# A change to a kernel

A Trainium2 kernel in raw Bass. Each change is traced through the code before it is run; then its result is given, and at the end why.

## The inputs

From the reference program:

~~~python
D_MODEL = 1024
BATCH = 1
SEQ = 1024
DEPTH = 1
CHUNK = 64
ATTN_HEAD_DIM = 64
ATTN_HEADS = (D_MODEL // 2) // ATTN_HEAD_DIM
ATTN_WIDTH = ATTN_HEADS * ATTN_HEAD_DIM
LEFT_CHUNKS = 8
BAND_CHUNKS = LEFT_CHUNKS + 1
REL_CLIP = 128
DN_HEAD_DIM = 128
DN_HEADS = (D_MODEL - ATTN_WIDTH) // DN_HEAD_DIM
DN_WIDTH = DN_HEADS * DN_HEAD_DIM
CONV_K = 4
FFN_HIDDEN = -(-8 * D_MODEL // (3 * 256)) * 256
IN_COLS = 3 * ATTN_WIDTH + 4 * DN_WIDTH + 2 * DN_HEADS
EPS = 1e-6
kernel_name = 'hymba_chunked_attn_gated_deltanet_block'
_drawn_inputs = setup_inputs
def setup_inputs(seed: int = 0) -> dict:
    key = jax.random.key(seed)
    ks = jax.random.split(key, 17)
    f32 = jnp.float32
    def nrm(k, shape, scale):
        return jax.random.normal(k, shape, f32) * scale
    def gain(k, n):
        return 1.0 + 0.01 * jax.random.normal(k, (DEPTH, n), f32)
    x = jax.random.normal(ks[0], (BATCH, SEQ, D_MODEL), f32)
    dt = jnp.exp(jax.random.uniform(ks[9], (DEPTH, DN_HEADS), f32, math.log(1e-3), math.log(1e-1)))
    return {
        'x': x,
        'norm_mix_g': gain(ks[1], D_MODEL),
        'w_in': nrm(ks[2], (DEPTH, D_MODEL, IN_COLS), D_MODEL ** -0.5),
        'attn_q_norm_g': gain(ks[3], ATTN_HEAD_DIM),
        'attn_k_norm_g': gain(ks[4], ATTN_HEAD_DIM),
        'rel_bias': nrm(ks[5], (DEPTH, 2 * REL_CLIP + 1, ATTN_HEADS), 0.1),
        'attn_out_norm_g': gain(ks[6], ATTN_WIDTH),
        'conv_w': nrm(ks[7], (DEPTH, CONV_K, 3 * DN_WIDTH), CONV_K ** -0.5),
        'a_log': jnp.log(jax.random.uniform(ks[8], (DEPTH, DN_HEADS), f32, 1.0, 16.0)),
        'dt_bias': dt + jnp.log(-jnp.expm1(-dt)),
        'dn_out_norm_g': gain(ks[10], DN_HEAD_DIM),
        'w_out': nrm(ks[11], (DEPTH, D_MODEL, D_MODEL), D_MODEL ** -0.5),
        'norm_ffn_g': gain(ks[12], D_MODEL),
        'w_gate': nrm(ks[13], (DEPTH, D_MODEL, FFN_HIDDEN), D_MODEL ** -0.5),
        'w_up': nrm(ks[14], (DEPTH, D_MODEL, FFN_HIDDEN), D_MODEL ** -0.5),
        'w_down': nrm(ks[15], (DEPTH, FFN_HIDDEN, D_MODEL), FFN_HIDDEN ** -0.5),
    }
def setup_inputs(seed=0):
    import zlib
    import numpy as np
    out = dict(_drawn_inputs(seed))
    spreads = {}
    factors = {'norm_mix_g': 4.31,
     'attn_q_norm_g': 7.999,
     'attn_k_norm_g': 8.0,
     'attn_out_norm_g': 64.0,
     'dn_out_norm_g': 31.357,
     'norm_ffn_g': 34.616,
     'rel_bias': 8.0}
    for name, (base, spread) in spreads.items():
        noise = np.random.default_rng([zlib.crc32(name.encode()), seed]).standard_normal(out[name].shape)
        drawn = base * np.exp(spread * noise) if base else spread * noise
        out[name] = __import__('jax').numpy.asarray(drawn.astype(out[name].dtype))
    for name, factor in factors.items():
        out[name] = (out[name] * factor).astype(out[name].dtype)
    return out
~~~

## The kernel

This version passes the check below. Parts that the changes do not touch are left out, as marked.

~~~python
from contextlib import ExitStack
import numpy as np
import concourse.bass as bass
from concourse import mybir
F32 = mybir.dt.float32
F32R = mybir.dt.float32r
ACT = mybir.ActivationFunctionType
ALU = mybir.AluOpType
ds = bass.ds
P = 128
T = 1024
D = 1024
NT = T // P
KT = D // P
HALF = 512
CHUNK = 64
DHA = 64
NHA = 8
# ... lines 19 to 26 left out
NF = FFN // P
# ... lines 28 to 31 left out
Q0, K0, V0, DQ0, DK0, DV0, Z0, NPROJ = 0, 4, 8, 12, 16, 20, 24, 28
U_GATES, U_TILE = 0, 1
U_OUT = U_TILE + NPROJ
N_UNITS = U_OUT + KT
# ... lines 36 to 39 left out
NPF = NF // 2
GATE, UP = 0, 1
ORDER = (1, 5, 7, 6, 2, 3, 4)
FIRST_PAIR = ((0, 1), (1, 1), (0, 2), (1, 2), (0, 5), (1, 5), (0, 7), (1, 7), (0, 6), (1, 6), (0, 3), (1, 3), (0, 4), (1, 4))
# ... lines 44 to 51 stand in the diff
DOWN_RAW_AT = {1: 0, 2: 2, 3: 3}
DOWN_ORDER = (1, 6, 2, 5, 7, 3, 4)
# ... lines 54 to 59 stand in the diff
             {"v_sum": 1, "u_sum": 2, "h11": 3, "c12": 4, "c22": 5, "h12": 6, "h22": 7, "c21": 8, "h21": 9,
              "sum_1": 10, "sum_3": 11, "sum_2": 12, "sum_4": 13})
# ... lines 62 to 64 left out
def dve_count(u, step, p):
    return len(DVE_STEPS[u]) * p + (DVE_STEPS if p else DVE_STEPS_0)[u][step]
S_DVE = {name: n + 1 for n, name in enumerate((
# ... lines 68 to 73 left out
def ge(eng, sem, value):
    if isinstance(value, int) and value <= 0:
        return
    eng.wait_ge(sem, value)
def at(t, per=1, plus=0):
    i, off = t
    return off * per + plus if i is None else i * (2 * per) + (off * per + plus)
def wait_apart(eng, sem, value, passed):
    if isinstance(value, int):
        ge(eng, sem, value)
    else:
# ... lines 85 to 91 stand in the diff
        def sem(name):
            return ctx.enter_context(nc.semaphore(name))
# ... lines 94 to 99 left out
        gq_col = sb("gq_col", [P, 1])
        gk_col = sb("gk_col", [P, 1])
# ... lines 102 to 117 left out
        def overlapped(*layouts):
            got = []
            for layout in layouts:
                with ExitStack() as stack:
                    got.append([sb(n, s, d, stack) for n, s, d in layout])
            return got
# ... lines 124 to 130 left out
        RAW, RAWG = raw_l[0], rawg_l[0]
        (split_l, hb_l) = overlapped([("SPLIT", [P, 2, 2, D], F32R)], [("HB", [P, 8, HALF], F32)])
        ctx.enter_context(nc.sbuf_tensor("region_split", [P, 4 * D], F32))
        SPLIT, HB = split_l[0], hb_l[0]
# ... lines 135 to 142 left out
        with ExitStack() as stack:
            HT = sb("HT", [P, 2, KT, T], F32R, stack)
# ... lines 145 to 151 stand in the diff
        DG, DB, KS, EX, DD, BR, PP, WT, VNEW, OSQ, ORS, STATE, NL, KB, VBD, IN, QD, KD, UT, TT = dna
# ... lines 153 to 165 stand in the diff
        PROJ = proj_l[0]
        LO, X2, HI, gain_ffn_bc, FXN, FJUNK = late_l
# ... lines 168 to 176 stand in the diff
        JUNK = PROJ[:, 16, :]
        EXT = PROJ[:, 15, :]
        ones, ones_pair = PROJ[:, 14, 0:P], PROJ[:, 14, P:2 * P]
# ... lines 180 to 182 left out
        ps = ctx.enter_context(nc.psum_tensor("ps", [P, 8, HALF], F32))
# ... lines 184 to 191 left out
        raw_in = [sem("raw_in0"), sem("raw_in1")]
        hi_done, split_done, unit_used = sem("hi_done"), sem("split_done"), sem("unit_used")
        nrm = {w: {n: sem(f"norm_{w}_{n}") for n in
# ... lines 195 to 199 left out
        def bank_pair(slot, base=0):
            b = base + 2 * slot
            return ps[:, b:b + 2, :]
        def unit_dma(sp, j, slot):
            sp.dma_start(RAW[:, slot, :], units[j, :, :] if isinstance(j, int)
                         else units[ds(j, 1), :, :].rearrange("u p n -> (u p) n")).then_inc(raw_in[slot], 16)
        def unit_split(pool, slot, turn, used, j, dst=None):
# ... lines 207 to 242 left out
        def columns_unit(pe, slot, bank, right, first=0, end=T):
# ... lines 244 to 254 left out
        def row_products(pe, bank, left, unit, first=True, last=True):
# ... lines 256 to 268 left out
        G = {n: sem("gate_" + n) for n in ("in", "act", "dve", "cum")}
        S = {n: sem("dn_" + n) for n in
             ("diag", "ks", "rows", "ex", "br", "exl", "sub", "pre", "dec", "qd", "gram", "in", "db", "nl", "turned",
              "kb", "kd", "vb", "u_masked", "u_first", "u_turned", "t_first", "wt_mm", "wt",
              "new_mm", "new", "out_mm", "kv_mm", "st", "osq", "osum", "oln", "ors", "of", "mixed")}
# ... lines 274 to 283 stand in the diff
            nt = min(qb + 1, BAND)
            return qb, s, nt, qb + 1 - nt
        def heads(bank):
# ... lines 287 to 299 left out
        def proj_banks(j):
            return PROJ[:, ds(j, 1), :].rearrange("p a (b c) -> p (a b) c", c=HALF)
        def out_bank(t):
            return 2 * t if t < 4 else 2 * (t % 2)
# ... lines 304 to 310 stand in the diff
                        ("s32", 0), ("add", 7), ("scale", 7)]
# ... lines 312 to 316 left out
        with nc.Block() as block:
            def down_load(sp, q):
                x, p = DOWN[q]
                i = DOWN_ORDER[x]
                s = q % RAWS
                if q >= RAWS:
# ... lines 323 to 336 stand in the diff
                    sp.dma_start(XIN[:, m, :], x[m * P:(m + 1) * P, :]).then_inc(x_in[m], 16)
                    if m == 1:
                        unit_dma(sp, 0, 0)
                    if m == 3:
                        unit_dma(sp, 1, 1)
                for half in range(2):
                    sp.dma_start(gq_col[half * 64:(half + 1) * 64, :], gain_q).then_inc(small_in, 16)
                    sp.dma_start(gk_col[half * 64:(half + 1) * 64, :], gain_k).then_inc(small_in, 16)
                sp.dma_start(gdn_col[:, :], gain_dn).then_inc(small_in, 16)
                sp.dma_start(gain_att_col[:, :], gain_att).then_inc(small_in, 16)
# ... lines 347 to 356 stand in the diff
                sp.wait_ge(S["qd"], NT)
# ... lines 358 to 360 left out
                for j in range(2 * ((U_OUT + 3) // 2), N_UNITS):
# ... lines 362 to 368 stand in the diff
                        F["kept_a" if t < 4 else "kept_b" if t < 6 else "raw_d_free"], 16)
# ... lines 370 to 394 stand in the diff
                        for t in range(NT):
                            sp.dma_start((XRA if t < 4 else XRB)[:, t % 4, :], kept[t * P:(t + 1) * P, :]).then_inc(R["x_in"], 16)
                    down_load(sp, q)
# ... lines 398 to 407 left out
            def dn_pool(pool, t):
# ... lines 409 to 427 left out
                pool.tensor_tensor(UT[:, p, :, :], NL[:, p, :, :], over_heads(level_mask[:, 0, :]),
                                   ALU.mult).then_inc(S["u_masked"], 1)
                pool.wait_ge(S["u_masked"], at(t, 1, 1))
                pool.tensor_tensor(UT[:, p, :, :], UT[:, p, :, :], over_heads(ident[:, :]),
                                   ALU.add).then_inc(S["u_first"], 1)
                wait_apart(pool, S["out_mm"], at(t, 1, 1), passed_pool)
# ... lines 434 to 461 stand in the diff
            def down_b(q, part):
                s = q % SLOTS
                return S324[:, s // 4, part, s % 4, :]
# ... lines 465 to 471 left out
            def _(pool):
# ... lines 473 to 525 left out
                for k in range(2, KT):
# ... lines 527 to 532 left out
                    if k == 4:
# ... lines 534 to 565 stand in the diff
                                       ALU.subtract).then_inc(R["b_lo"], 1)
# ... lines 567 to 658 left out
            def s1_act(act, m):
                act.wait_ge(F["s_dve"], S_DVE[f"s1_{m}"])
                act.activation(HI[:, 0:4, m * P:(m + 1) * P], X2[:, m - 4, HALF:T].rearrange("p (k c) -> p k c", c=P),
                               ACT.Copy).then_inc(F["s_act"], 1)
            def s_act(act, k, two):
                act.wait_ge(F["s_dve"], S_DVE[f"s{(3, 2, 4)[k]}_{two}"])
# ... lines 665 to 678 stand in the diff
                if i == 1:
                    act.wait_ge(F["prod"], n + 1)
                    if p:
                        act.wait_ge(B[u]["dve"], dve_count(u, "c21", p - 1))
                    act.activation((UV0, UV1)[u][:, 0, :], bank, ACT.Copy).then_inc(B[u]["act"], 1)
                if i == 5:
                    act.wait_ge(F["prod"], n + 1)
                    if p:
                        act.wait_ge(B[u]["dve"], dve_count(u, "c22", p - 1))
# ... lines 688 to 703 stand in the diff
                product_act(act, n)
            def down_act(act, q):
                x, p = DOWN[q]
                if q >= SLOTS:
# ... lines 708 to 714 stand in the diff
                act.activation(down_b(q, 0), RAB[:, q % RAWS, 1, :], ACT.Copy).then_inc(R["hi"], 1)
            def block_passed(eng, q):
                x, p = DOWN[q]
                if p == NPF - 1:
                    eng.wait_ge(R["done"], 4 * (x + 1))
# ... lines 720 to 726 left out
            def _(act):
# ... lines 728 to 772 left out
                def dn_qk_tile(t):
                    conv_tile(act, t, proj_tile(at(t)), lambda: side_scale(act, back(t, 1), back(t, 5), 1))
# ... lines 775 to 784 stand in the diff
                                   scale=taps[:, j - DQ0, CONV - 1:CONV]).then_inc(conv_first, 1)
                    if j == DV0:
                        side_scale(act, (None, DV0 - 1), (None, DV0 - 5), 1)
# ... lines 788 to 854 left out
                for step, m in FFN_NORM_ACT:
# ... lines 856 to 864 left out
                    else:
                        weight_cast(act, m)
# ... lines 867 to 885 stand in the diff
                down_act(act, 0)
                step_act(act, NPROD - 3)
# ... lines 888 to 912 left out
            def conv_taps(dve, t):
                dve.wait_ge(conv_first, at(t, 1, 1 - DQ0))
                for d in range(1, CONV):
                    y = PROJ[:, ds(at(t), 1), d:T].rearrange("p a c -> p (a c)")
                    if d > 1:
                        dve.wait_ge(conv_tap, at(t, 2, d - 1 - 2 * DQ0))
                    dve.scalar_tensor_tensor(
# ... lines 920 to 925 stand in the diff
                ge(dve, S["in"], at(t))
                dve.tensor_tensor(DD[:, :, :], heads(4), over_cols(tile_cols(gcum, at(t))),
                                  ALU.subtract).then_inc(S["sub"], 1)
# ... lines 929 to 1003 left out
            def part_dve(dve, m):
                dve.wait_ge(nrm["ffn"]["hi"], m + 1)
                bank = ps[:, 5 + 2 * (m % 2), :]
                dve.tensor_tensor(X2[:, m - 4, HALF:T], bank, X2[:, m - 4, 0:HALF], ALU.add).then_inc(F["s_dve"], 1)
# ... lines 1008 to 1021 left out
                dve.tensor_tensor(w, a_part(0, 0, two), w, ALU.subtract).then_inc(F["s_dve"], 1)
                dve.wait_ge(F["s_dve"], S_DVE[f"s3half_{two}"])
                dve.tensor_tensor(w, w, a_part(1, 0, two), ALU.add).then_inc(F["s_dve"], 1)
# ... lines 1025 to 1027 left out
                dve.tensor_tensor(w, w, a_part(0, 0, two), ALU.subtract).then_inc(F["s_dve"], 1)
                dve.wait_ge(F["s_dve"], S_DVE[f"s2half_{two}"])
                dve.tensor_tensor(w, w, a_part(1, 0, two), ALU.subtract).then_inc(F["s_dve"], 1)
# ... lines 1031 to 1033 left out
                dve.tensor_tensor(w, a_part(0, 4, two), w, ALU.subtract).then_inc(F["s_dve"], 1)
                dve.wait_ge(F["s_dve"], S_DVE[f"s4half_{two}"])
                dve.tensor_tensor(w, w, a_part(1, 4, two), ALU.add).then_inc(F["s_dve"], 1)
# ... lines 1037 to 1040 left out
            def product_dve(dve, n):
                p, u, i = PRODUCTS[n]
                bank = ps[:, 4 * u + BANK_AT[i], :]
                U, V = (UV0, UV1)[u][:, 0, :], (UV0, UV1)[u][:, 1, :]
                if i == 7:
                    dve.wait_ge(F["prod"], n + 1)
                    dve.wait_ge(B[u]["act"], act_count(u, "v", p))
                    dve.tensor_tensor(V, bank, V, ALU.add).then_inc(B[u]["dve"], 1)
                if i == 6:
                    dve.wait_ge(F["prod"], n + 1)
                    dve.wait_ge(B[u]["act"], act_count(u, "u", p))
                    dve.tensor_tensor(U, bank, U, ALU.add).then_inc(B[u]["dve"], 1)
# ... lines 1053 to 1093 stand in the diff
                dve.wait_ge(F["down_t"], 4 * p + 1)
                dve.tensor_tensor(RAWD[:, 1, :], RAWD[:, 3, :], RAWD[:, 1, :], ALU.subtract).then_inc(F["down_t"], 1)
                dve.wait_ge(F["down_t"], 4 * p + 2)
                dve.tensor_tensor(RAWD[:, 3, :], RAWD[:, 3, :], RAWD[:, 0, :], ALU.subtract).then_inc(F["down_t"], 1)
                dve.wait_ge(F["down_t"], 4 * p + 3)
                dve.tensor_tensor(RAWD[:, 2, :], RAWD[:, 2, :], RAWD[:, 3, :], ALU.subtract).then_inc(F["down_t"], 1)
# ... lines 1100 to 1120 left out
            def _(dve):
# ... lines 1122 to 1153 left out
                dve.scalar_tensor_tensor(out=gstep[:, :, :], in0=gstep[:, :, :], scalar=-1.0,
                                         in1=alog_row[:, :].unsqueeze(1).to_broadcast([P, NT, NHD]),
                                         op0=ALU.mult, op1=ALU.mult).then_inc(G["dve"], 1)
                dve.tensor_scalar(gq_col[:, :], gq_col[:, :], float(DHA) ** -0.5, None, ALU.mult).then_inc(J["q_gain"], 1)
                dve.wait_ge(J["q_gain"], 1)
                def attention_qk(t, gain):
# ... lines 1160 to 1173 stand in the diff
                                        ).then_inc(G["dve"], 1)
                conv_taps(dve, (None, DQ0))
# ... lines 1176 to 1182 left out
                dve.scalar_tensor_tensor(out=nbeg[:, :, :], in0=nbeg[:, :, :], scalar=-1.0, in1=beta[:, :, :],
                                         op0=ALU.mult, op1=ALU.mult).then_inc(G["dve"], 1)
                side_split(dve, (None, DQ0), (None, DQ0 - 4))
                def dn_qk(t, scale, split=True):
                    conv_taps(dve, t)
# ... lines 1188 to 1198 stand in the diff
                        conv_taps(dve, (None, j))
                        side_back(dve, j - 1)
                side_back(dve, DV0 + 3)
# ... lines 1202 to 1204 left out
                with dve.Fori(0, NPAIR // 2) as i:
                    dve.tensor_copy(KA[:, 0, :], proj_tile(i * 2 + K0)).then_inc(J["q"], 1)
                    dve.tensor_copy(QB[:, 0, :], proj_tile(i * 2 + Q0)).then_inc(J["q"], 1)
                    for u in range(2 * NU + 3):
# ... lines 1209 to 1215 left out
                        if u < 2 * NU:
                            slot = u // NU
# ... lines 1218 to 1448 left out
            def dn_pe(pe, t, before, after):
# ... lines 1450 to 1463 left out
                for lv in range(1, LEVELS):
# ... lines 1465 to 1482 left out
                    for c in range(2):
# ... lines 1484 to 1488 left out
                        for h in range(2):
                            if lv < LEVELS - 1:
                                bank, left, right = 2 * c + 1, UT[:, p, 2 * c + h, :], PP[:, 2 * c + h, :]
                            else:
                                bank, left, right = 2 * c, PP[:, 2 * c + h, :], UT[:, p, 2 * c + h, :]
# ... lines 1494 to 1510 left out
            def left_block(i, part, k):
                if i in (3, 6, 7):
                    return S324[:, {7: 0, 6: 1, 3: 2}[i], part, k, :]
                t, cols = (HI, LO)[part], slice(0, HALF) if i in (1, 2) else slice(HALF, T)
                return t[:, k + (4 if i in (2, 4) else 0), cols]
            def product_pe(pe, n):
                p, u, i = PRODUCTS[n]
                bank = 4 * u + BANK_AT[i]
# ... lines 1519 to 1539 left out
                if i == 4:
                    pe.wait_ge(B[u]["dve"], dve_count(u, "v_sum", p))
# ... lines 1542 to 1548 stand in the diff
            def down_pe(pe, q):
                x, p = DOWN[q]
                i = DOWN_ORDER[x]
                bank = 4 if i in (6, 5, 3) else 0
# ... lines 1553 to 1699 left out
def kernel(x, norm_mix_g, w_in, attn_q_norm_g, attn_k_norm_g, rel_bias, attn_out_norm_g, conv_w, a_log, dt_bias,
# ... lines 1701 to 1721 left out
    args = {n: nc.dram_tensor(n, a.shape, F32, kind="ExternalInput").ap() for n, a in arrays.items()}
    bias_ext = nc.dram_tensor("bias_ext", (NHA, 6 * P), F32, kind="Internal").ap()
# ... lines 1724 to 1732 stand in the diff
~~~

## The check

Each version is built for the chip and then run in the instruction-level simulator with its race detector on. The run must end, and the outputs must be finite and agree with the reference within bounds. A version can fail by a data race, a semaphore race, a deadlock, NaN or inf, wrong values, a read of memory that it has not written, or a refusal by the build. The simulator fills memory that was never written with NaN and refuses most reads of bytes that still belong to an earlier tile.

## Change 1, to the kernel above

~~~diff
--- before.py
+++ after.py
@@ -44,8 +44,22 @@
 PRODUCTS = [(0, u, i) for u, i in FIRST_PAIR] + [(p, u, i) for p in range(1, NPF) for u in (GATE, UP) for i in ORDER]
 PLACE = {key: n for n, key in enumerate(PRODUCTS)}
 NPROD = len(PRODUCTS)
-RING = 4
-RAW_AT = {1: 0, 5: 0, 6: 0, 2: 1, 4: 1, 7: 2, 3: 3}
+RING, BLOCKS = 7, 8
+RAW_AT = {1: 0, 2: 1, 3: 3}
+SUM_AT = {5: 0, 4: 1, 7: 2, 6: 3}
+QUADS = [(p, u) for p in range(NPF) for u in range(2)]
+QUAD_BUFS, QUAD_LAG, DOWN_LAG = 3, 4, 15
+QUADS_OF = {}
+for _j in range(16):
+    for _n in range(2 if _j % 2 and _j < 12 else 1):
+        QUADS_OF.setdefault(_j, []).append(sum(map(len, QUADS_OF.values())))
+NQUAD = len(QUADS)
+def quad_count(k):
+    return 16 * (k // QUAD_BUFS + 1)
+def quads_before(slot):
+    return len(range(slot, NQUAD, QUAD_BUFS)) if slot < QUAD_BUFS else 0
+def block_count(n):
+    return 16 * (quads_before(n % RAWS) + n // RAWS + 1)
 BANK_AT = {1: 0, 2: 0, 6: 1, 5: 2, 3: 2, 7: 3, 4: 3}
 HID_AT = {1: 0, 2: 1, 4: 2, 5: 3, 6: 4, 7: 5, 3: 6}
 DOWN_AT = {5: 0, 7: 1, 4: 2, 6: 3}
@@ -54,6 +68,8 @@
 DOWN = [(x, p) for x in range(len(DOWN_ORDER)) for p in range(NPF)]
 NDOWN = len(DOWN)
 SLOTS, RAWS = 8, 4
+def down_in_count(q):
+    return 16 * (quads_before(q % RAWS) + len(range(q % RAWS, NPROD, RAWS)) + 2 * (q // RAWS + 1))
 ACT_STEPS = ({"u": 1, "v": 2, "g11": 3, "g12": 4, "g22": 5, "g21": 6}, {"u": 1, "v": 2})
 ACT_STEPS_0 = ({"u": 1, "g11": 2, "v": 3, "g12": 4, "g22": 5, "g21": 6}, {"u": 1, "v": 2})
 DVE_STEPS = ({"v_sum": 1, "u_sum": 2, "c12": 3, "c22": 4, "c21": 5},
@@ -85,7 +101,7 @@
         eng.wait_ge(sem, value)
         eng.sem_inc(passed, 1)
 def hymba_block(nc, x, units, gain_mix, gain_q, gain_k, bias_rev, gain_att, conv_w, a_log, dt_bias,
-                gain_dn, gain_ffn, w_gate, w_up, w_down, bias_ext, bias_rows, kept, hidden, down_t, out):
+                gain_dn, gain_ffn, w_gate, w_up, w_down, bias_ext, bias_rows, kept, hidden, down_t, sums, out):
     with ExitStack() as ctx:
         def sb(name, shape, dt=F32, stack=ctx):
             return stack.enter_context(nc.sbuf_tensor(name, shape, dt))
@@ -145,7 +161,7 @@
         (att, dna, outs, ffn1, ffn2) = overlapped(
             att_layout, dn_layout,
             [("WO", [P, KT - 2, 2, D], F32R)],
-            [("S324", [P, 3, 2, 4, HALF], F32R), ("WR", [P, RING, 2, HALF], F32R)],
+            [("S324", [P, 3, 2, 4, HALF], F32R), ("WR", [P, 4, 2, HALF], F32R)],
             [("pad_s", [P, 2, 2, 4, HALF], F32), ("UVD", [P, 2, 4, HALF], F32)])
         ctx.enter_context(nc.sbuf_tensor("region1", [P, 2 * KT * T], F32))
         _, QB, KA, VB, BIAS, SX, PT = att
@@ -153,13 +169,15 @@
         WO = outs[0]
         S324, WR = ffn1
         UVD = ffn2[1]
-        (proj_l, late_l, mix_l, sq_l, uv_l, rawu_l, xr_l) = overlapped(
+        (proj_l, late_l, mix_l, sq_l, uv_l, wx_l, hb1_l, rawu_l, xr_l) = overlapped(
             [("PROJ", [P, NPROJ, T], F32)],
             [("LO", [P, KT, T], F32R), ("X2", [P, NT, T], F32), ("HI", [P, KT, T], F32R), ("gain_ffn_bc", [P, T], F32),
              ("FXN", [P, 2, T], F32), ("FJUNK", [P, T], F32)],
             [("MIX", [P, KT, T], F32)],
             [("pad_sq", [P, DV0 + 2, T], F32), ("SQS", [P, 2, T], F32R)],
-            [("pad_uv", [P, 3 * KT + 1, T], F32), ("UV1", [P, 2, HALF], F32)],
+            [("pad_uv", [P, 3 * KT, T], F32), ("UV1", [P, 2, HALF], F32)],
+            [("pad_wx", [P, 3 * KT + 1, T], F32), ("WX", [P, RING - 4, 2, HALF], F32R)],
+            [("pad_hb", [P, KT, T], F32), ("HB1", [P, 8, HALF], F32)],
             [("pad_raw", [P, KT, T], F32), ("RAB", [P, RAWS, 2, HALF], F32), ("RAWU", [P, 4, HALF], F32),
              ("RAWD", [P, 4, HALF], F32)],
             [("pad_x", [P, 4, T], F32), ("XRA", [P, 4, T], F32), ("pad_y", [P, 12, T], F32), ("XRB", [P, 4, T], F32)])
@@ -168,9 +186,13 @@
         MIX = mix_l[0]
         SQS = sq_l[1]
         UV1 = uv_l[1]
+        WX, HB1 = wx_l[1], hb1_l[1]
         RAB, RAWU, RAWD = rawu_l[1:]
         XRA, XRB = xr_l[1], xr_l[3]
         ctx.enter_context(nc.sbuf_tensor("region2", [P, NPROJ * T], F32))
+        def quad(k):
+            b = 16 + 2 * (k % QUAD_BUFS)
+            return PROJ[:, b:b + 2, :].rearrange("p a (b c) -> p (a b) c", c=HALF)
         XIN = PROJ[:, 20:28, :]
         gain_mix_bc = PROJ[:, 19, :]
         XN = PROJ[:, 17:19, :]
@@ -274,10 +296,11 @@
         C = [{n: sem(f"dn_half{c}_{n}") for n in ("p_mm", "p", "t_mm", "t", "u_mm", "u")} for c in range(2)]
         mix_hi, mix_lo = sem("mix_hi"), sem("mix_lo")
         F = {n: sem("ffn_" + n) for n in
-             ("raw_d", "kept_a", "kept_b", "raw_d_free", "cast", "lo", "prod", "sum_g", "sum_u", "s_dve", "s_act", "h_out", "down_t")}
+             ("raw_d", "kept_a", "kept_b", "raw_d_free", "cast", "lo", "prod", "sums", "sums_out", "s_dve", "s_act", "down_t")}
+        h_out = [sem("ffn_h_out0"), sem("ffn_h_out1")]
         B = [{n: sem(f"ffn_{'gu'[u]}_{n}") for n in ("act", "dve")} for u in range(2)]
         R = {n: sem("down_" + n) for n in ("hi", "a_lo", "b_lo", "block", "done", "copied", "x", "x_in")}
-        ab_in = [sem(f"down_raw_in{i}") for i in range(RAWS)]
+        block_in = [sem(f"block_in{i}") for i in range(RAWS)]
         NU = 2 * NT
         def unit_of(w):
             qb, s = TILE_ORDER[w // 2], w % 2
@@ -304,7 +327,7 @@
         HTP = (HT[:, 0, :, :], HT[:, 1, :, :])
         FFN_NORM_ACT = [("stats", 0), ("stats", 1), ("stats", 2), ("stats", 3), ("hi", 0), ("hi", 1), ("stats", 4),
                         ("hi", 2), ("hi", 3), ("stats", 5), ("part", 4), ("cast", 0), ("part", 5), ("stats", 6), ("s1", 4),
-                        ("s1", 5), ("cast", 1), ("cast", 2), ("stats", 7)]
+                        ("s1", 5), ("cast", 1), ("cast", 2), ("cast", 3), ("stats", 7)]
         FFN_NORM_DVE = [("add", 0), ("add", 1), ("add", 2), ("add", 3), ("scale", 0), ("scale", 1), ("add", 4),
                         ("lo", 0), ("scale", 2), ("lo", 1), ("scale", 3), ("add", 5), ("lo", 2), ("scale", 4),
                         ("lo", 3), ("scale", 5), ("add", 6), ("part", 4), ("scale", 6), ("part", 5), ("s1", 4), ("s1", 5),
@@ -323,14 +346,40 @@
                     sp.wait_ge(R["a_lo"], q - RAWS + 1)
                     sp.wait_ge(R["b_lo"], q - RAWS + 1)
                 else:
-                    sp.wait_ge(F["s_dve"], S_DVE["s4lo_1"])
-                sp.wait_ge(F["h_out"], 16 * (p + 1))
-                sp.dma_start(RAB[:, s, 0, :], hidden[p, :, HID_AT[i], :]).then_inc(ab_in[s], 16)
+                    sp.wait_ge(F["cast"], NPROD)
+                    sp.wait_ge(h_out[1], 16 * (NPF // 2))
+                sp.wait_ge(h_out[p % 2], 16 * (p // 2 + 1))
+                sp.dma_start(RAB[:, s, 0, :], hidden[p, :, HID_AT[i], :]).then_inc(block_in[s], 16)
                 if i in DOWN_AT:
                     sp.wait_ge(F["raw_d_free"], 32 + 16 * (p + 1))
-                    sp.dma_start(RAB[:, s, 1, :], down_t[p, :, DOWN_AT[i], :]).then_inc(ab_in[s], 16)
+                    sp.dma_start(RAB[:, s, 1, :], down_t[p, :, DOWN_AT[i], :]).then_inc(block_in[s], 16)
                 else:
-                    sp.dma_start(RAB[:, s, 1, :], w_down[p, :, DOWN_RAW_AT[i], :]).then_inc(ab_in[s], 16)
+                    sp.dma_start(RAB[:, s, 1, :], w_down[p, :, DOWN_RAW_AT[i], :]).then_inc(block_in[s], 16)
+            def quad_load(sp, k):
+                p, u = QUADS[k]
+                sp.dma_start(quad(k), (w_gate, w_up)[u][p]).then_inc(block_in[k % QUAD_BUFS], 16)
+            def quad_store(sp, k):
+                p, u = QUADS[k]
+                sp.wait_ge(F["sums"], 3 * (k + 1))
+                sp.dma_start(sums[p, u], quad(k)).then_inc(F["sums_out"], 16)
+                if k + QUAD_BUFS < NQUAD:
+                    sp.wait_ge(F["sums_out"], 16 * (k + 1))
+                    quad_load(sp, k + QUAD_BUFS)
+            def block_load(sp, n):
+                p, u, i = PRODUCTS[n]
+                if n >= BLOCKS:
+                    sp.wait_ge(F["lo"], n - BLOCKS + 1)
+                if n >= RAWS:
+                    sp.wait_ge(F["cast"], n - RAWS + 1)
+                src = (w_gate, w_up)[u][p, :, RAW_AT[i], :] if i in RAW_AT else sums[p, u, :, SUM_AT[i], :]
+                sp.dma_start(raw_block(n), src).then_inc(block_in[n % RAWS], 16)
+            def raw_block(n):
+                return (RAWG, RAWU)[n % BLOCKS // 4][:, n % 4, :]
+            def weights(n):
+                s = n % RING
+                return WR[:, s, :, :] if s < 4 else WX[:, s - 4, :, :]
+            def hid(p):
+                return (HB, HB1)[p % 2]
             @block.sync
             def _(sp):
                 for m in range(NT):
@@ -347,10 +396,15 @@
                 sp.dma_start(taps[:, :, :], conv_w).then_inc(small_in, 16)
                 sp.dma_start(alog_row[:, :], a_log.partition_broadcast(P)).then_inc(small_in, 16)
                 sp.dma_start(dtb_row[:, :], dt_bias.partition_broadcast(P)).then_inc(small_in, 16)
-                with sp.Fori(1, (U_OUT + 3) // 2) as i:
-                    for slot in range(2):
-                        sp.wait_ge(split_done, i * 2 + (slot - 1))
-                        unit_dma(sp, i * 2 + slot, slot)
+                for j in range(2, 2 * ((U_OUT + 3) // 2)):
+                    sp.wait_ge(split_done, j - 1)
+                    unit_dma(sp, j, j % 2)
+                    if j == 3:
+                        sp.wait_ge(nrm["inp"]["turned"], NT)
+                        for k in range(QUAD_BUFS):
+                            quad_load(sp, k)
+                    for k in QUADS_OF.get(j - QUAD_LAG, ()):
+                        quad_store(sp, k)
                 sp.wait_ge(A["mix"], 4)
                 for m in range(4):
                     sp.dma_start(X2[:, m, :], x[m * P:(m + 1) * P, :]).then_inc(x_in[m], 16)
@@ -362,7 +416,9 @@
                     sp.wait_ge(split_done, j - 1)
                     unit_dma(sp, j, j % 2)
                 sp.wait_ge(split_done, N_UNITS)
-                sp.dma_start(RAWG[:, :, :], w_gate[0]).then_inc(raw_in[GATE], 16)
+                sp.wait_ge(F["sums_out"], 16 * NQUAD)
+                for n in range(4):
+                    block_load(sp, n)
                 for t in range(NT):
                     sp.wait_ge(rows_added, t + 1)
                     sp.dma_start(kept[t * P:(t + 1) * P, :], X2[:, t, :]).then_inc(
@@ -370,25 +426,25 @@
                     if t == 6:
                         sp.wait_ge(nrm["ffn"]["xn"], 6)
                         sp.wait_ge(F["kept_b"], 32)
-                        sp.dma_start(RAWU[:, :, :], w_up[0]).then_inc(raw_in[UP], 16)
-                for p in range(NPF):
-                    if p == 0:
-                        sp.wait_ge(nrm["ffn"]["xn"], NT)
-                    sp.wait_ge(F["raw_d_free"], 32 + 16 * p)
-                    sp.dma_start(RAWD[:, :, :], w_down[p]).then_inc(F["raw_d"], 16)
-                    if p + 1 < NPF:
-                        sp.wait_ge(F["lo"], PLACE[p, GATE, 4] + 1)
-                        sp.dma_start(RAWG[:, :, :], w_gate[p + 1]).then_inc(raw_in[GATE], 16)
-                    sp.wait_ge(F["down_t"], 4 * (p + 1))
-                    sp.dma_start(down_t[p], RAWD[:, :, :]).then_inc(F["raw_d_free"], 16)
-                    if p + 1 < NPF:
-                        sp.wait_ge(F["lo"], PLACE[p, UP, 4] + 1)
-                        sp.dma_start(RAWU[:, :, :], w_up[p + 1]).then_inc(raw_in[UP], 16)
-                    else:
-                        for q in range(SLOTS):
-                            down_load(sp, q)
-                    sp.wait_ge(B[UP]["dve"], dve_count(UP, "sum_4", p))
-                    sp.dma_start(hidden[p], HB[:, 0:7, :]).then_inc(F["h_out"], 16)
+                        for n in range(4, BLOCKS):
+                            block_load(sp, n)
+                sp.wait_ge(nrm["ffn"]["xn"], NT)
+                for n in range(BLOCKS, NPROD + DOWN_LAG):
+                    if n < NPROD:
+                        block_load(sp, n)
+                    for p in range(NPF):
+                        if n == PLACE[p, GATE, 2] + DOWN_LAG - 10:
+                            sp.wait_ge(F["raw_d_free"], 32 + 16 * p)
+                            sp.dma_start(RAWD[:, :, :], w_down[p]).then_inc(F["raw_d"], 16)
+                        if n == PLACE[p, GATE, 2] + DOWN_LAG:
+                            sp.wait_ge(F["down_t"], 4 * (p + 1))
+                            sp.dma_start(down_t[p], RAWD[:, :, :]).then_inc(F["raw_d_free"], 16)
+                        if n == PLACE[p, UP, 4] + DOWN_LAG:
+                            if p == NPF - 1:
+                                for q in range(SLOTS):
+                                    down_load(sp, q)
+                            sp.wait_ge(B[UP]["dve"], dve_count(UP, "sum_4", p))
+                            sp.dma_start(hidden[p], hid(p)[:, 0:7, :]).then_inc(h_out[p % 2], 16)
                 for q in range(SLOTS, NDOWN):
                     if q == 16:
                         sp.wait_ge(F["prod"], NPROD)
@@ -434,28 +490,10 @@
                 wait_apart(pool, S["ex"], at(t, 1, 1), passed_pool)
                 pool.tensor_tensor(QD[:, p, :, :], PROJ[:, DQ0:DQ0 + NHD, tokens(t)], EX[:, :, :],
                                    ALU.mult).then_inc(S["qd"], 1)
-            def raw_block(u, k):
-                return (RAWG, RAWU)[u][:, k, :]
-            def weight_lo(pool, p, u, i):
-                n = PLACE[p, u, i]
+            def weight_lo(pool, n):
                 pool.wait_ge(F["cast"], n + 1)
-                pool.tensor_tensor(WR[:, n % RING, 1, :], raw_block(u, RAW_AT[i]), WR[:, n % RING, 0, :].bitcast(F32),
+                pool.tensor_tensor(weights(n)[:, 1, :], raw_block(n), weights(n)[:, 0, :].bitcast(F32),
                                    ALU.subtract).then_inc(F["lo"], 1)
-            def weight_sum_1(pool, p, u):
-                done = F["sum_u" if u else "sum_g"]
-                pool.wait_ge(F["lo"], PLACE[p, u, 1] + 1)
-                pool.tensor_tensor(raw_block(u, 0), raw_block(u, 2), raw_block(u, 0), ALU.subtract).then_inc(done, 1)
-                pool.wait_ge(done, 4 * p + 1)
-                pool.tensor_tensor(raw_block(u, 2), raw_block(u, 3), raw_block(u, 2), ALU.subtract).then_inc(done, 1)
-            def weight_sum_2(pool, p, u):
-                done = F["sum_u" if u else "sum_g"]
-                pool.wait_ge(F["lo"], PLACE[p, u, 5] + 1)
-                pool.tensor_tensor(raw_block(u, 0), raw_block(u, 3), raw_block(u, 0), ALU.subtract).then_inc(done, 1)
-            def weight_sum_3(pool, p, u):
-                done = F["sum_u" if u else "sum_g"]
-                pool.wait_ge(F["lo"], PLACE[p, u, 2] + 1)
-                pool.wait_ge(done, 4 * p + 3)
-                pool.tensor_tensor(raw_block(u, 1), raw_block(u, 1), raw_block(u, 0), ALU.subtract).then_inc(done, 1)
             def down_a(q, part):
                 s = q % SLOTS
                 return (HI, LO)[part][:, s % 4, (s // 4) * HALF:(s // 4 + 1) * HALF]
@@ -534,32 +572,8 @@
                         pool.wait_ge(S["mixed"], NT + FREE0)
                     j = U_OUT + k
                     unit_split(pool, j % 2, j // 2 + 1, 0, j + 1, WO[:, k - 2, :, :])
-                weight_lo(pool, 0, GATE, 1)
-                weight_sum_1(pool, 0, GATE)
-                weight_lo(pool, 0, UP, 1)
-                weight_sum_1(pool, 0, UP)
-                weight_lo(pool, 0, GATE, 2)
-                weight_lo(pool, 0, UP, 2)
-                weight_lo(pool, 0, GATE, 5)
-                weight_sum_2(pool, 0, GATE)
-                weight_lo(pool, 0, UP, 5)
-                weight_sum_2(pool, 0, UP)
-                weight_sum_3(pool, 0, GATE)
-                weight_sum_3(pool, 0, UP)
-                for i in (7, 6, 3, 4):
-                    weight_lo(pool, 0, GATE, i)
-                    weight_lo(pool, 0, UP, i)
-                for p in range(1, NPF):
-                    for u in (GATE, UP):
-                        weight_lo(pool, p, u, 1)
-                        weight_sum_1(pool, p, u)
-                        weight_lo(pool, p, u, 5)
-                        weight_sum_2(pool, p, u)
-                        for i in (7, 6, 2):
-                            weight_lo(pool, p, u, i)
-                        weight_sum_3(pool, p, u)
-                        for i in (3, 4):
-                            weight_lo(pool, p, u, i)
+                for n in range(NPROD):
+                    weight_lo(pool, n)
                 for q in range(NDOWN):
                     pool.wait_ge(R["hi"], 2 * q + 2)
                     pool.tensor_tensor(down_b(q, 1), RAB[:, q % RAWS, 1, :], down_b(q, 0).bitcast(F32),
@@ -665,14 +679,12 @@
                 act.wait_ge(unit_used, N_UNITS)
                 act.activation(s_part(k, 0, two), s_whole(k, two), ACT.Copy).then_inc(F["s_act"], 1)
             def weight_cast(act, n):
-                p, u, i = PRODUCTS[n]
                 if n >= RING:
                     act.wait_ge(F["prod"], n - RING + 1)
-                if i == 1:
-                    act.wait_ge(raw_in[u], 16 * ((N_UNITS + 1 - u) // 2 + p + 1))
-                if i in (5, 7, 6, 4):
-                    act.wait_ge(F["sum_u" if u else "sum_g"], 4 * p + (5, 7, 6, 4).index(i) + 1)
-                act.activation(WR[:, n % RING, 0, :], raw_block(u, RAW_AT[i]), ACT.Copy).then_inc(F["cast"], 1)
+                elif n >= 4:
+                    act.wait_ge(nrm["ffn"]["turned"], NT)
+                act.wait_ge(block_in[n % RAWS], block_count(n))
+                act.activation(weights(n)[:, 0, :], raw_block(n), ACT.Copy).then_inc(F["cast"], 1)
             def product_act(act, n):
                 p, u, i = PRODUCTS[n]
                 bank = ps[:, 4 * u + BANK_AT[i], :]
@@ -688,16 +700,16 @@
                     act.activation((UV0, UV1)[u][:, 1, :], bank, ACT.Copy).then_inc(B[u]["act"], 1)
                 if i == 2 and u == GATE:
                     act.wait_ge(F["prod"], n + 1)
-                    ge(act, F["h_out"], 16 * p)
-                    act.activation(HB[:, 0, :], bank, ACT.Silu).then_inc(B[GATE]["act"], 1)
+                    ge(act, h_out[p % 2], 16 * (p // 2))
+                    act.activation(hid(p)[:, 0, :], bank, ACT.Silu).then_inc(B[GATE]["act"], 1)
                 if i == 3 and u == GATE:
                     act.wait_ge(B[GATE]["dve"], dve_count(GATE, "c12", p))
-                    act.activation(HB[:, 1, :], HB[:, 1, :], ACT.Silu).then_inc(B[GATE]["act"], 1)
+                    act.activation(hid(p)[:, 1, :], hid(p)[:, 1, :], ACT.Silu).then_inc(B[GATE]["act"], 1)
                     act.wait_ge(B[GATE]["dve"], dve_count(GATE, "c22", p))
-                    act.activation(HB[:, 2, :], HB[:, 2, :], ACT.Silu).then_inc(B[GATE]["act"], 1)
+                    act.activation(hid(p)[:, 2, :], hid(p)[:, 2, :], ACT.Silu).then_inc(B[GATE]["act"], 1)
                 if i == 4 and u == GATE:
                     act.wait_ge(B[GATE]["dve"], dve_count(GATE, "c21", p))
-                    act.activation(HB[:, 7, :], HB[:, 7, :], ACT.Silu).then_inc(B[GATE]["act"], 1)
+                    act.activation(hid(p)[:, 7, :], hid(p)[:, 7, :], ACT.Silu).then_inc(B[GATE]["act"], 1)
             def step_act(act, n):
                 if n + RING - 1 < NPROD:
                     weight_cast(act, n + RING - 1)
@@ -708,7 +720,7 @@
                     block_passed(act, q - SLOTS)
                 else:
                     act.wait_ge(F["prod"], PLACE[NPF - 1, UP, (1 if q < 4 else 5)] + 1)
-                act.wait_ge(ab_in[q % RAWS], 32 * (q // RAWS + 1))
+                act.wait_ge(block_in[q % RAWS], down_in_count(q))
                 act.activation(down_a(q, 0), RAB[:, q % RAWS, 0, :], ACT.Copy).then_inc(R["hi"], 1)
                 if q < SLOTS:
                     act.wait_ge(F["prod"], PLACE[NPF - 1, UP, (7 if q < 4 else 6)] + 1)
@@ -775,10 +787,10 @@
                     conv_square(act, t)
                 conv_tile(act, (None, DQ0), proj_tile(DQ0))
                 conv_square(act, (None, DQ0))
-                with act.Fori(DQ0 // 2, DQ0 // 2 + 3) as i:
-                    for off in (1, 2):
-                        dn_qk_tile((i, off))
-                dn_qk_tile((None, DV0 - 1))
+                for j in range(DQ0 + 1, DV0):
+                    if j == DK0:
+                        act.wait_ge(F["sums_out"], 16 * NQUAD)
+                    dn_qk_tile((None, j))
                 for j in range(DV0, DV0 + 4):
                     act.wait_ge(unit_used, U_TILE + j + 1)
                     act.activation(proj_banks(j), bank_pair(slot_of((None, j)), 4), ACT.Copy,
@@ -867,19 +879,27 @@
                 s_act(act, 0, 0)
                 s_act(act, 1, 0)
                 part_act(act, 6)
-                step_act(act, 0)
+                product_act(act, 0)
                 s1_act(act, 6)
-                step_act(act, 1)
-                step_act(act, 2)
+                product_act(act, 1)
+                product_act(act, 2)
                 part_act(act, 7)
                 s1_act(act, 7)
-                step_act(act, 3)
+                weight_cast(act, 4)
+                weight_cast(act, 5)
+                product_act(act, 3)
                 s_act(act, 0, 1)
-                step_act(act, 4)
+                weight_cast(act, 6)
+                product_act(act, 4)
                 s_act(act, 1, 1)
-                step_act(act, 5)
+                weight_cast(act, 7)
+                product_act(act, 5)
                 s_act(act, 2, 0)
                 s_act(act, 2, 1)
+                weight_cast(act, 8)
+                weight_cast(act, 9)
+                weight_cast(act, 10)
+                weight_cast(act, 11)
                 for n in range(6, NPROD - 4):
                     step_act(act, n)
                 step_act(act, NPROD - 4)
@@ -920,6 +940,15 @@
                         out=y, in0=bank_pair(slot_of(t), 4).rearrange("p b c -> p (b c)")[:, 0:T - d],
                         scalar=taps[:, ds(at(t, 1, -DQ0), 1), CONV - 1 - d], in1=y,
                         op0=ALU.mult, op1=ALU.add).then_inc(conv_tap if d < CONV - 1 else banks_free, 1)
+            def weight_sums(dve, j):
+                for k in QUADS_OF.get(j, ()):
+                    b = quad(k)
+                    dve.wait_ge(block_in[k % QUAD_BUFS], quad_count(k))
+                    dve.tensor_tensor(b[:, 0:3:2, :], b[:, 2:4, :], b[:, 0:3:2, :], ALU.subtract).then_inc(F["sums"], 1)
+                    dve.wait_ge(F["sums"], 3 * k + 1)
+                    dve.tensor_tensor(b[:, 3, :], b[:, 3, :], b[:, 0, :], ALU.subtract).then_inc(F["sums"], 1)
+                    dve.wait_ge(F["sums"], 3 * k + 2)
+                    dve.tensor_tensor(b[:, 1, :], b[:, 1, :], b[:, 3, :], ALU.subtract).then_inc(F["sums"], 1)
             def dn_dve_sub(dve, t):
                 dve.wait_ge(S["ex"], at(t, 1, 1))
                 ge(dve, S["kd"], at(t, 4))
@@ -1053,41 +1082,41 @@
                 if i == 2 and u == UP:
                     dve.wait_ge(F["prod"], n + 1)
                     dve.wait_ge(B[GATE]["act"], act_count(GATE, "g11", p))
-                    dve.tensor_tensor(HB[:, 0, :], bank, HB[:, 0, :], ALU.mult).then_inc(B[UP]["dve"], 1)
+                    dve.tensor_tensor(hid(p)[:, 0, :], bank, hid(p)[:, 0, :], ALU.mult).then_inc(B[UP]["dve"], 1)
                 if i == 3:
                     dve.wait_ge(F["prod"], n + 1)
                     dve.wait_ge(B[u]["dve"], dve_count(u, "u_sum", p))
                     if u == GATE:
-                        ge(dve, F["h_out"], 16 * p)
-                    dve.tensor_tensor(HB[:, 3 if u else 1, :], bank, U, ALU.add).then_inc(B[u]["dve"], 1)
+                        ge(dve, h_out[p % 2], 16 * (p // 2))
+                    dve.tensor_tensor(hid(p)[:, 3 if u else 1, :], bank, U, ALU.add).then_inc(B[u]["dve"], 1)
                     dve.wait_ge(B[u]["dve"], dve_count(u, "v_sum", p))
-                    dve.tensor_tensor(HB[:, 4 if u else 2, :], V, U, ALU.add).then_inc(B[u]["dve"], 1)
+                    dve.tensor_tensor(hid(p)[:, 4 if u else 2, :], V, U, ALU.add).then_inc(B[u]["dve"], 1)
                     if u == UP:
                         dve.wait_ge(B[GATE]["act"], act_count(GATE, "g12", p))
                         dve.wait_ge(B[UP]["dve"], dve_count(UP, "c12", p))
-                        dve.tensor_tensor(HB[:, 1, :], HB[:, 3, :], HB[:, 1, :], ALU.mult).then_inc(B[UP]["dve"], 1)
+                        dve.tensor_tensor(hid(p)[:, 1, :], hid(p)[:, 3, :], hid(p)[:, 1, :], ALU.mult).then_inc(B[UP]["dve"], 1)
                         dve.wait_ge(B[GATE]["act"], act_count(GATE, "g22", p))
                         dve.wait_ge(B[UP]["dve"], dve_count(UP, "c22", p))
-                        dve.tensor_tensor(HB[:, 2, :], HB[:, 4, :], HB[:, 2, :], ALU.mult).then_inc(B[UP]["dve"], 1)
+                        dve.tensor_tensor(hid(p)[:, 2, :], hid(p)[:, 4, :], hid(p)[:, 2, :], ALU.mult).then_inc(B[UP]["dve"], 1)
                 if i == 4:
                     dve.wait_ge(F["prod"], n + 1)
-                    dve.tensor_tensor(HB[:, 5 if u else 7, :], bank, U, ALU.add).then_inc(B[u]["dve"], 1)
+                    dve.tensor_tensor(hid(p)[:, 5 if u else 7, :], bank, U, ALU.add).then_inc(B[u]["dve"], 1)
                     if u == UP:
                         dve.wait_ge(B[GATE]["act"], act_count(GATE, "g21", p))
                         dve.wait_ge(B[UP]["dve"], dve_count(UP, "c21", p))
-                        dve.tensor_tensor(HB[:, 7, :], HB[:, 5, :], HB[:, 7, :], ALU.mult).then_inc(B[UP]["dve"], 1)
+                        dve.tensor_tensor(hid(p)[:, 7, :], hid(p)[:, 5, :], hid(p)[:, 7, :], ALU.mult).then_inc(B[UP]["dve"], 1)
                         hidden_sums(dve, p)
             def hidden_sums(dve, p):
                 dve.wait_ge(B[UP]["dve"], dve_count(UP, "h21", p))
                 dve.wait_ge(B[UP]["dve"], dve_count(UP, "h22", p))
-                dve.tensor_tensor(HB[:, 3, :], HB[:, 7, :], HB[:, 2, :], ALU.add).then_inc(B[UP]["dve"], 1)
+                dve.tensor_tensor(hid(p)[:, 3, :], hid(p)[:, 7, :], hid(p)[:, 2, :], ALU.add).then_inc(B[UP]["dve"], 1)
                 dve.wait_ge(B[UP]["dve"], dve_count(UP, "h11", p))
-                dve.tensor_tensor(HB[:, 5, :], HB[:, 0, :], HB[:, 7, :], ALU.subtract).then_inc(B[UP]["dve"], 1)
+                dve.tensor_tensor(hid(p)[:, 5, :], hid(p)[:, 0, :], hid(p)[:, 7, :], ALU.subtract).then_inc(B[UP]["dve"], 1)
                 dve.wait_ge(B[UP]["dve"], dve_count(UP, "sum_1", p))
-                dve.tensor_tensor(HB[:, 4, :], HB[:, 3, :], HB[:, 0, :], ALU.subtract).then_inc(B[UP]["dve"], 1)
+                dve.tensor_tensor(hid(p)[:, 4, :], hid(p)[:, 3, :], hid(p)[:, 0, :], ALU.subtract).then_inc(B[UP]["dve"], 1)
                 dve.wait_ge(B[UP]["dve"], dve_count(UP, "h12", p))
                 dve.wait_ge(B[UP]["dve"], dve_count(UP, "sum_2", p))
-                dve.tensor_tensor(HB[:, 6, :], HB[:, 1, :], HB[:, 4, :], ALU.subtract).then_inc(B[UP]["dve"], 1)
+                dve.tensor_tensor(hid(p)[:, 6, :], hid(p)[:, 1, :], hid(p)[:, 4, :], ALU.subtract).then_inc(B[UP]["dve"], 1)
             def down_sums(dve, p):
                 dve.wait_ge(F["raw_d"], 16 * (p + 1))
                 dve.tensor_tensor(RAWD[:, 0, :], RAWD[:, 1, :], RAWD[:, 0, :], ALU.subtract).then_inc(F["down_t"], 1)
@@ -1160,14 +1189,14 @@
                     side_split(dve, t, t)
                     side_norm(dve, back(t, 1), back(t, 1), gain[:, 0:1])
                 side_split(dve, (None, 0), (None, 0))
-                with dve.Fori(0, 2) as i:
-                    for off in (1, 2):
-                        attention_qk((i, off), gq_col)
-                for j in range(K0 + 1, V0):
-                    attention_qk((None, j), gk_col)
+                weight_sums(dve, 0)
+                for j in range(Q0 + 1, V0):
+                    attention_qk((None, j), gq_col if j <= K0 else gk_col)
+                    weight_sums(dve, j)
                 side_norm(dve, (None, V0 - 1), (None, V0 - 1), gk_col[:, 0:1])
                 for j in range(V0, V0 + 4):
                     side_back(dve, j)
+                    weight_sums(dve, j)
                     if j == V0:
                         dve.wait_ge(G["cum"], 1)
                         dve.tensor_copy(gcum[:, :, :], ps[:, 3, 0:NT * NHD].rearrange("p (m c) -> p m c", c=NHD)
@@ -1188,11 +1217,10 @@
                     side_norm(dve, back(t, 1), back(t, 5), scale)
                     if split:
                         side_split(dve, t, back(t, 4))
-                with dve.Fori(DQ0 // 2, DQ0 // 2 + 2) as i:
-                    for off in (1, 2):
-                        dn_qk((i, off), float(P) ** -0.5)
-                for j in range(DK0 + 1, DV0):
-                    dn_qk((None, j), 1.0)
+                weight_sums(dve, DQ0)
+                for j in range(DQ0 + 1, DV0):
+                    dn_qk((None, j), float(P) ** -0.5 if j <= DK0 else 1.0)
+                    weight_sums(dve, j)
                 dn_qk((None, DV0), 1.0, False)
                 for j in range(DV0, DV0 + 4):
                     if j > DV0:
@@ -1542,7 +1570,7 @@
                 for k in range(4):
                     for part in range(2):
                         for other in range(2 - part):
-                            mm = pe.matmul(ps[:, bank, :], WR[:, n % RING, part, k * P:(k + 1) * P], left_block(i, other, k),
+                            mm = pe.matmul(ps[:, bank, :], weights(n)[:, part, k * P:(k + 1) * P], left_block(i, other, k),
                                            start=(i in (1, 5, 6, 7) and k == 0 and part == 0 and other == 0),
                                            stop=(k == 3 and part == 1), skip_group_check=i in (2, 3, 4))
                 mm.then_inc(F["prod"], 1)
@@ -1724,9 +1752,10 @@
     bias_rows = nc.dram_tensor("bias_rows", (NPAIR, 2, P, KEYS), F32, kind="Internal").ap()
     kept = nc.dram_tensor("kept", (T, D), F32, kind="Internal").ap()
     hidden = nc.dram_tensor("hidden", (NPF, P, 7, HALF), F32, kind="Internal").ap()
+    sums = nc.dram_tensor("sums", (NPF, 2, P, 4, HALF), F32, kind="Internal").ap()
     down_t = nc.dram_tensor("down_t", (NPF, P, 4, HALF), F32, kind="Internal").ap()
     out = nc.dram_tensor("out", (T, D), F32, kind="ExternalOutput").ap()
-    hymba_block(nc, bias_ext=bias_ext, bias_rows=bias_rows, kept=kept, hidden=hidden, down_t=down_t,
+    hymba_block(nc, bias_ext=bias_ext, bias_rows=bias_rows, kept=kept, hidden=hidden, down_t=down_t, sums=sums,
                 out=out, **args)
     r = run_bass_kernel_spmd(nc, [arrays], core_ids=[0])
     return r.results[0]["out"].reshape(1, T, D)
~~~

### Trace

1. Hunks in order.
- Constants: `RING, BLOCKS = 7, 8`, `RAW_AT`, `SUM_AT`, `QUADS`, `QUADS_OF`, `QUAD_BUFS, QUAD_LAG, DOWN_LAG` = 3, 4, 15, and count helpers over `QUAD_BUFS` = 3 and `RAWS` = 4.
- Layouts: `WR` keeps 4 slots, `WX` adds 3, `HB1` is new, `UV1` moves one row down, `quad(k)` sits on PROJ rows 16 to 21.
- Semaphores: `sums`, `sums_out`, `h_out[2]` and `block_in[4]` replace `sum_g/u`, `h_out` and `ab_in`.
- Sync queue: quad loads and stores are added, the unit loop is unrolled, blocks are loaded per product, and the RAWD/down_t/hidden traffic moves inside one loop over n.
- Pool: the sums are removed and `weight_lo` runs over n. ACT: cast waits and order change, and `hid(p)` replaces HB. DVE: `weight_sums` and `hid(p)`. PE: `weights(n)`. DRAM: `sums`.

2. Constants. FFN = 2816, so NF = 22, NPF = 11, NPROD = 154 and NQUAD = 22. `QUADS_OF` gives 0:[0], 1:[1,2], 2:[3], … 11:[16,17], 12:[18], … 15:[21]. `setdefault` adds an empty list before the sum, so numbering is consecutive and all 22 quads appear.

3. Region rows (one row is 1024 words). LO 0–7, X2 8–15, HI 16–23, gain_ffn_bc 24, FXN 25–26, FJUNK 27. `UV1` is now row 24, `WX` rows 25–27 (3·2·512 = 3072 words), `HB1` rows 8–11, the same as `RAB`; RAWU 12–13, RAWD 14–15. Everything ends at row 28 = NPROJ, so nothing grows.

4. Quad loop. At sync j = 3, `sp.wait_ge(nrm["inp"]["turned"], NT)` precedes loads 0 to 2, so the XN, gain and XIN rows of the input norm are finished by then. The store of quads at j−4 comes after `unit_dma(sp, j, …)`: at j = 4 units 0–4 are issued while DVE needs tile 0, which is unit 1. At j = 19 quad 21 is stored, inside the range 2..31. No circular wait appears here.

5. Quad semaphores. Quad 3 reuses buffer 0 after `sp.wait_ge(F["sums_out"], 16 * (k + 1))` with k = 0. DVE waits `quad_count(3)` = 32 on `block_in[0]`. A middle quad, k = 10 in slot 1, waits 64; the last, k = 21 in slot 0, waits 128. One load per semaphore is in flight. ACT waits 16·22 on `sums_out` before it processes DK0 = 16, covering rows 16–21.

6. Arithmetic of the sums. First b0 = b2−b0 and b2 = b3−b2 in one instruction: the first half reads old b2 before the second half overwrites it. Then b3 = b3−new b0 after `3 * k + 1`, and b1 = b1−b3 after `3 * k + 2`. `SUM_AT` 5:0, 7:2, 6:3, 4:1 selects the same differences as the removed Pool code. The VectorE operands are fp32 SBUF tiles of shape [128, 2, 512] or [128, 512], which are legal.

7. Block loads. `block_count(0)` = 16·(8+0+1) = 144, matching eight quad loads on slot 0. Slots 1 and 2 hold seven, slot 3 none. From n = 4 a load waits `cast >= n-3`, so its semaphore is settled. From n = 8 it also waits `lo >= n-7`, so the raw block is free. Down loads add 32 per turn after `cast >= 154`; `down_in_count(0)` = 16·(8+39+2) agrees.

8. Is `UV1` on gain_ffn_bc written while DVE still scales tile 7? ACT reaches `product_act(act, 1)` after `s1_act(act, 6)`, which waits S_DVE["s1_6"]. The printed DVE list ends with `("scale", 7)` and holds only s1 4 and 5, so s1_6 follows scale 7 on DVE. That wait orders the write. `WX` casts 4 to 6 wait `nrm["ffn"]["turned"]` = NT, after FXN is consumed.

9. HB1 over X2 rows 0–3: the first write belongs to p = 1, product 18 or later, behind `F["prod"]`. Product 3 of p = 0 (n = 10) reads S324's third entry; PE's wait for it is left out, but the operand cannot be ready before s4. RAB loads wait `h_out[1]` = 16·5, the odd p's 1, 3, 5, 7, 9. That use is covered.

10. Sync loop over n: `for n in range(BLOCKS, NPROD + DOWN_LAG)` runs 8..168. Three conditions hang on it. The hidden store: PLACE[10,UP,4] = 153, +15 = 168, the last trip, reached. For p = 0, PLACE[0,UP,4] = 13, giving 28. The down_t store: PLACE[0,GATE,2] + 15. The RAWD load: PLACE[0,GATE,2] + 5.

11. PLACE[0,GATE,2] comes from `FIRST_PAIR` = ((0,1),(1,1),(0,2),…), with pairs (u, i). GATE with i = 2 is index 2. So the load `if n == PLACE[p, GATE, 2] + DOWN_LAG - 10` wants n = 7 for p = 0, while the loop begins at 8. Is n = 7 served elsewhere? Blocks 4 to 7 go through `block_load` at t == 6, which touches only RAWG/RAWU. The old `sp.dma_start(RAWD[:, :, :], w_down[p])`, which ran for p = 0 too, is deleted. Thus `w_down[0]` is never loaded.

12. Consequence. For p = 1, PLACE = 14+4 = 18, so its load stands at n = 23. Before that, at n = 17, the queue meets `sp.wait_ge(F["down_t"], 4 * (p + 1))` with p = 0, needing 4. `down_t` is raised by DVE's `down_sums`, whose first line is `dve.wait_ge(F["raw_d"], 16 * (p + 1))`, needing 16. `raw_d` is raised only by the RAWD load, and none has been issued. The sync queue waits on DVE and DVE on the sync queue. The call site of `down_sums` is left out, but no placement raises `raw_d`.

13. Can the sync queue fail to reach n = 17? Block 17 needs `cast >= 14` and `lo >= 10`; those follow products 0 to 7, unless DVE already stands in `down_sums(0)`, which is the same stall met sooner. For p = 0, 2+15−10 = 7 against a loop that begins at 8 leaves no trip.

14. Weighing. Slot counts, buffer overlaps and sums close on printed lines. The missed trip n = 7 is certain on every schedule: `raw_d` stays 0, `down_t` stays 0, and the loads after block 17 never issue. The forecast is a deadlock between the sync queue and DVE; an unseen build limit or race before that point is the only alternative.

Verdict before the run: it deadlocks (chance of passing: 3 in 100).

### Result

The version deadlocked.

~~~text
DeadlockException: Deadlock detected!
simulate(): machine quiescent with 49 timeline(s) still parked — deadlock:
  core 0 I-10119: parked on SemWait { wait: SyncWait { sync_type: semaphore, id: 241, ant_name: Some("ffn_g_dve"), wait_mode: sem_ge_imm, wait_value: Some(5), wait_reg: None }, receive_overhead_ns: 29 }
  core 0 I-1559: parked on SemWait { wait: SyncWait { sync_type: semaphore, id: 230, ant_name: Some("ffn_cast"), wait_mode: sem_ge_imm, wait_value: Some(19), wait_reg: None }, receive_overhead_ns: 35 }
~~~

## Trying a fix

Steps 11 and 12 found it. The `ffn_cast` wait for 19 fits the 18 blocks, 0 to 17, loaded before the sync queue stops at n = 17; the `ffn_g_dve` wait for 5 likely concerns `c21` of p = 0, behind `down_sums(0)`.

~~~diff
--- before.py
+++ after.py
@@ -434,5 +434,5 @@
                         block_load(sp, n)
                     for p in range(NPF):
-                        if n == PLACE[p, GATE, 2] + DOWN_LAG - 10:
+                        if n == max(BLOCKS, PLACE[p, GATE, 2] + DOWN_LAG - 10):
                             sp.wait_ge(F["raw_d_free"], 32 + 16 * p)
                             sp.dma_start(RAWD[:, :, :], w_down[p]).then_inc(F["raw_d"], 16)
~~~

For p = 0 the load now stands at n = 8, behind the `xn` wait and `raw_d_free` >= 32; p = 1 stays at 23. Block 8 needs only `cast` >= 5 and `lo` >= 1, which the failed run passed without `raw_d`. The down_t and hidden trips, 17 to 159 and 28 to 168, all lie in the loop. What remains is a fault that the stall hid, such as a race on `HB1` or `RAB`. Chance of passing: 80 in 100.

The patched version passed the check.

The pass confirms that the load for `p` = 0 was the only fault that the check could find. It is a cure: trip 8 now emits the load, and the loads from `p` = 1 on keep their trips. It gives up nothing of the change. The `c21` reading was a guess at left-out lines, marked likely. The patched version was not run on a chip.

## Why change 1 failed

The deciding rule is that a wait for at least a count ends only when its increments arrive; it follows from the code. Before the change, `for p in range(NPF)` issued the `RAWD` load in its own body, so each `p` had one whatever the product order. The Trainium skill's hang guide lists unsatisfiable semaphore waits among the causes of a hang, so a chip would hang too (not run).

The trace in hindsight. Step 11 decided it, by computing 7 against a loop that begins at 8; step 12 closed the cycle.

Step 13 is false in "those follow products 0 to 7": block 17 needs `cast` >= 14, the cast of 13 waits `prod` >= 7, and so products 0 to 6 suffice. The conclusion is unaffected.

Steps 12 and 13 leave the call of `down_sums` to left-out lines, and step 9's claim about the third S324 entry rests on an unprinted PE wait. Step 14 is therefore too strong in saying that the buffer overlaps close on printed lines. The failing run settles that sync issued block 17, but it does not test the later stores, the reuse of rows by `HB1` and `RAB`, and the `hid(p)` lines from `p` = 1 on. The patched version keeps those lines and the `down_t` store at trip 17, and its pass shows them sound under the check.

To carry over. When per-stage DMA loads become trips of a shared loop chosen by equality on a computed index, evaluate that index for every stage against the loop's bounds, especially where the first stage uses another order. A skipped trip drops the semaphore increment that its consumer waits for.
